# A change to a kernel

A Trainium2 kernel in Tile. Each change is traced through the code before it is run; then its result is given, and at the end why.

## The inputs

From the reference program:

~~~python
D_MODEL = 1024
BATCH = 1
SEQ = 256
DEPTH = 1
N_META = 16
BLOCK = 128
LEAD_PAD = BLOCK - N_META
SB_HEAD_DIM = 64
SB_WIDTH = D_MODEL // 2
SB_HEADS = SB_WIDTH // SB_HEAD_DIM
HG_HEAD_DIM = 128
HG_WIDTH = D_MODEL - SB_WIDTH
HG_HEADS = HG_WIDTH // HG_HEAD_DIM
MIX_WIDTH = SB_WIDTH + HG_WIDTH
IN_SPLITS = [SB_WIDTH, SB_WIDTH, SB_WIDTH, HG_WIDTH, HG_WIDTH, HG_WIDTH, HG_WIDTH]
IN_PROJ_WIDTH = sum(IN_SPLITS)
N_GROUPS = 4
EXPERTS_PER_GROUP = 8
N_EXPERTS = N_GROUPS * EXPERTS_PER_GROUP
TOP_K_IN_GROUP = 2
EXPERT_FF = D_MODEL // 2
MOE_BLOCK = 128
EPS = 1e-6
DEPTH_2 = 2
N_MEM = 256
HEAD_DIM = 64
MAIN_W = 3 * D_MODEL // 4
N_HEADS = MAIN_W // HEAD_DIM
MEM_HEADS = 4
MEM_W = D_MODEL - MAIN_W
MEM_HEAD_DIM = MEM_W // MEM_HEADS
MIX_W = MAIN_W + MEM_W
NSA_KV_HEADS = 1
NSA_KV_W = NSA_KV_HEADS * HEAD_DIM
CMP_LEN = 32
CMP_STRIDE = 16
CMP_HIDDEN = 4 * HEAD_DIM
SLC_BLOCK = 64
SLC_TOPK = 16
WINDOW = 512
NSA_Q_CHUNK = 64
FORCE_SCORE = 1.0e4
MOBA_BLOCK = 256
def setup_inputs(seed=0):
    out = dict(first_inputs(seed))
    for name, value in second_inputs(seed + 1).items():
        if name != "x":
            out[name + "_2"] = value
    return out
def setup_inputs(seed=0):
    import zlib
    import numpy as np
    out = dict(_drawn_inputs(seed))
    spreads = {}
    factors = {'hg_gain': 3.282,
     'g_ffn': 2.777,
     'b_router_group': 7.214,
     'b_router_expert': 6.059,
     'g_final': 2.701,
     'a_cmp_pe_k_2': 8.0,
     'a_cmp_w1_k_2': 3.085,
     'a_cmp_w2_k_2': 3.262,
     'a_cmp_pe_v_2': 6.098,
     'a_w_mem_kv_2': 2.828,
     'b_w_mem_kv_2': 2.88,
     'ffn_conv_b_2': 8.0}
    for name, (base, spread) in spreads.items():
        noise = np.random.default_rng([zlib.crc32(name.encode()), seed]).standard_normal(out[name].shape)
        drawn = base * np.exp(spread * noise) if base else spread * noise
        out[name] = jnp.asarray(drawn.astype(out[name].dtype))
    for name, factor in factors.items():
        out[name] = (out[name] * factor).astype(out[name].dtype)
    return out
~~~

## The kernel

This version passes the check below. Parts that the changes do not touch are left out, as marked.

~~~python
from contextlib import ExitStack
import numpy as np
import concourse.bass as bass
import concourse.tile as tile
from concourse import mybir
F32 = mybir.dt.float32
F32R = mybir.dt.float32r
I32 = mybir.dt.int32
U32 = mybir.dt.uint32
AF = mybir.ActivationFunctionType
ALU = mybir.AluOpType
AX = mybir.AxisListType
PSUM = bass.MemoryType.PSUM
DRAM = bass.MemoryType.DRAM
D = 1024
PA, PB = 24, 6
EPS = 1e-6
LEVELS = (64, 32, 16, 8, 4, 2, 1)
W_OUT = (0, 1, 4, 5, 6, 7, 2, 3)
def shape_consts():
    p = np.arange(128)[:, None] % 64
    j = np.arange(64)[None, :]
    lev = []
    for L in LEVELS[1:]:
        lev.append((p // (2 * L) == j // (2 * L)) & (p % (2 * L) < L) & (j % (2 * L) >= L))
    lev.append(p == j)
    return np.concatenate(lev, axis=1).astype(np.float32)
class Ctx:
    pass
def make(tc, I, out, tap):
    K = Ctx()
    nc = K.nc = tc.nc
    K.tc, K.I, K.out, K.tap = tc, I, out, tap
    def mm(o, a, b, start, stop):
        return nc.tensor.matmul(o, a, b, start=start, stop=stop, skip_group_check=True)
    def bank():
        return K.psp.tile([128, 512], F32, name="ps", tag="ps")
    def wtile():
        return K.ring.tile([128, 4096], F32, name="wt", tag="wt")
    def rpow(dst, src, scale, eps, on=nc.gpsimd):
        n = dst.shape[-1]
        on.tensor_scalar(out=dst, in0=src, scalar1=scale, scalar2=eps, op0=ALU.mult, op1=ALU.add)
        return nc.gpsimd.tensor_tensor(out=dst, in0=dst, in1=K.mhalf[:, 0:n], op=ALU.pow).ins
    def split(src, dims, dst=None, on=nc.vector):
        wh, wl = dst or (K.wsp.tile([128, 1024], F32R, name=n, tag=n) for n in ("wh", "wl"))
        n = 1
        for d in dims:
            n *= d
        wh, wl = [t[:, 0:n].rearrange("p (a b) -> p a b", a=dims[0]) for t in (wh, wl)]
        with ExitStack() as es:
            if K.nbehind:
                K.nbehind -= 1
                for i in K.behind:
                    es.enter_context(tc.issue_after(i))
# ... lines 55 to 64 stand in the diff
    return K
def mixer(K):
    nc, tc, I, tap, mm, bank, rpow, split = K.nc, K.tc, K.I, K.tap, K.mm, K.bank, K.rpow, K.split
    ident, epsr, h = K.ident, K.epsr, K.h
    V = nc.vector
    p1 = ExitStack()
    a0 = p1.enter_context(tc.tile_pool(name="a0", bufs=1))
    p2 = ExitStack()
    a1 = p2.enter_context(tc.tile_pool(name="a1", bufs=1))
    early = ExitStack()
    e1 = early.enter_context(tc.tile_pool(name="e1", bufs=1))
# ... lines 76 to 84 stand in the diff
    prm = e1.tile([24, 128], F32, name="prm")
    rb = a1.tile([33, NH], F32, name="rb")
    oh = e1.tile([33, 384], F32, name="oh")
    V.memset(rb, 1e30)
    w_in = I["w_in"][0].rearrange("(k p) f -> p k f", p=128)
    w_out = I["w_out"][0].rearrange("(k p) f -> p k f", p=128)
    quarters = [w_in[:, :, 512 * s + 128 * c:512 * s + 128 * c + 128] if s not in (2, 5) else
                w_in[:, 2 * c:2 * c + 2, 512 * s:512 * s + 512] for s in (4, 3, 6, 0, 1, 2, 5) for c in range(4)]
    quarters += [w_out[:, k:k + 1] for k in W_OUT]
    qtile = K.wtile()
    views, loads = [], []
    def refill():
        n = len(views)
        if n < len(quarters):
            q = quarters[n]
            v = qtile[:, 1024 * (n % 4):1024 * (n % 4) + 1024].rearrange("p (a b) -> p a b", a=q.shape[1])
            loads.append(nc.sync.dma_start(v, q))
            views.append(v)
    def small(dst, src):
        nc.sync.dma_start(dst, src.rearrange("o (c p) -> (o c) p", p=128))
    refill()
    refill()
    small(prm[0:8], I["lb_logits"])
    refill()
    small(prm[8:12], I["sb_gain"])
    small(prm[12:16], I["hg_gain"])
    small(prm[16:24], I["g_ffn"])
    refill()
    nc.sync.dma_start(rb[0:32], I["rel_bias_2"])
    nc.sync.dma_start(oh, I["c_rel"])
    negtri = a1.tile([128, 128], F32, name="negtri")
    nc.gpsimd.memset(negtri, -1.0)
    nc.gpsimd.affine_select(out=negtri, in_=negtri, pattern=[[-1, 128]], compare_op=ALU.is_ge,
                            fill=0.0, base=0, channel_multiplier=1)
    negone = a1.tile([128, 128], F32, name="negone")
    V.memset(negone, -1.0)
    bd64 = a1.tile([128, 128], F32, name="bd64")
    V.memset(bd64, 0.0)
    V.memset(bd64[0:64, 0:64], 1.0 / 64)
    V.memset(bd64[64:128, 64:128], 1.0 / 64)
    o128 = a1.tile([128, 128], F32, name="o128")
    V.memset(o128, 1.0 / 128)
    ones = a1.tile([128, 128], F32, name="ones")
    V.memset(ones, 1.0)
    metri = a1.tile([128, 128], F32, name="metri")
    V.memset(metri, 0.0)
    am = a1.tile([128, 8, 32], F32, name="am")
    V.memset(am, 0.0)
    def weights():
        for n in range(28):
            v = views[n]
            yield split(v, v.shape[1:], on=nc.gpsimd if n == 0 else V), v
            if n < 20:
                refill()
            if n in (18, 21, 24):
                with tc.issue_after(loads[-1].ins):
                    K.fetch(n // 3 - 5)
        yield None
    stream = weights()
    pend = []
    def parts():
        pend.append(next(stream))
        return pend.pop(0)
    an = e1.tile([128, 2, D], F32, name="an")
    mq = e1.tile([16, D], F32, name="mq")
    ssq, rstd = ([a1.tile([128, 1], F32, name=f"{n}{t}") for t in range(3)] for n in ("ssq", "rstd"))
    V.memset(ssq[2], 1.0)
    gmix = a1.tile([128, 8], F32, name="gmix")
    par = a1.tile([128, 24], F32, name="par")
    sbg = par[:, 8:12]
    hgg = par[:, 12:16]
    ah = a0.tile([128, 8, 272], F32R, name="ah")
    al = a0.tile([128, 8, 272], F32R, name="al")
    ohr = a1.tile([33, 384], F32R, name="ohr")
    def factor(t):
        return rpow(rstd[t], ssq[t], 1.0 / D, EPS, V)
    def scale(t):
        V.tensor_scalar(out=an[:, t], in0=h[:, t], scalar1=rstd[t], scalar2=None, op0=ALU.mult)
    with tc.manual_schedule():
        K.pulse(PA)
# ... lines 165 to 178 stand in the diff
        pend.append(next(stream))
        pss = [bank() for _ in range(8)]
        for t in range(2):
            for k in range(8):
                ks = slice(128 * k, 128 * k + 128)
# ... lines 184 to 193 stand in the diff
                                    in_=negone[32 * j:32 * j + 32, 0:32], pattern=[[-1, 32]],
                                    compare_op=ALU.is_ge, fill=0.0, base=0, channel_multiplier=1)
            nc.gpsimd.affine_select(out=metri[32 * j:32 * j + 32, 32 * j:32 * j + 32],
                                    in_=metri[32 * j:32 * j + 32, 32 * j:32 * j + 32], pattern=[[0, 32]],
                                    compare_op=ALU.is_ge, fill=0.0, base=15, channel_multiplier=-1)
    am_ = nc.gpsimd.tensor_tensor(out=am[:, :, 0:16], in0=ah[:, :, 0:16].bitcast(F32), in1=al[:, :, 0:16].bitcast(F32),
                                  op=ALU.add)
    pp = bank()
    nc.tensor.transpose(pp[:, 0:24], prm, ident[0:24, 0:24])
    V.tensor_copy(par, pp[:, 0:24])
    V.tensor_copy(ohr, oh)
    early.close()
    with tc.issue_after(getattr(am_, "ins", am_)):
        early_loads(K, par[:, 16:24])
    mixh, mixl = ah[:, :, 16:272], al[:, :, 16:272]
    a2 = p2.enter_context(tc.tile_pool(name="a2", bufs=2))
    p3, p4 = ExitStack(), ExitStack()
    a3 = p3.enter_context(tc.tile_pool(name="a3", bufs=1, side="right"))
    a4 = p4.enter_context(tc.tile_pool(name="a4", bufs=1))
    lbx = a1.tile([128, 4], F32, name="lbx")
    lb = a1.tile([128, 4], F32, name="lb")
    omlb = a1.tile([128, 4], F32, name="omlb")
    V.tensor_tensor(out=lbx, in0=par[:, 0:4], in1=par[:, 4:8], op=ALU.subtract)
    nc.scalar.activation(lb, lbx, AF.Sigmoid)
    V.tensor_scalar(out=omlb, in0=lb, scalar1=-1.0, scalar2=1.0, op0=ALU.mult, op1=ALU.add)
    work = [[] for _ in range(11)] + [[lambda: biases(K, a1, rb, ohr)]]
    def fill():
        if work:
            for f in work.pop(0):
                f()
    def proj_T(c0, evac):
        n = 272 - c0
        for c in range(4):
            (wh, wl), _ = parts()
            po = bank()
            for k in range(8):
                mm(po[:, 0:n], wh[:, k], ah[:, k, c0:], k == 0, False)
                mm(po[:, 0:n], wh[:, k], al[:, k, c0:], False, False)
            for k in range(8):
                mm(po[:, 0:n], wl[:, k], ah[:, k, c0:], False, k == 7)
            evac(c, po[:, 0:n])
            fill()
    def proj_N(dst, dstm):
        V.memset(dstm, 0.0)
        po = [bank() for _ in range(2)]
        pm = bank()
        for kp in range(4):
            (wh, wl), wt = parts()
            for kk in range(2):
                k = 2 * kp + kk
                for t in range(2):
                    ts = slice(16 + 128 * t, 144 + 128 * t)
                    mm(po[t], ah[:, k, ts], wh[:, kk], k == 0, False)
                    mm(po[t], al[:, k, ts], wh[:, kk], False, False)
                    mm(po[t], ah[:, k, ts], wl[:, kk], False, k == 7)
                for j in range(4):
                    mm(pm[32 * j:32 * j + 32, 0:128], am[:, k], wt[:, kk, 128 * j:128 * j + 128], k == 0, k == 7)
            refill()
            if kp < 3:
                fill()
        for t in range(2):
            nc.scalar.copy(dst[:, t], po[t])
        for j in range(4):
            V.tensor_copy(dstm[32 * j:32 * j + 32, j], pm[32 * j:32 * j + 32, 0:128])
        fill()
    hk = a3.tile([128, 4, 256], F32, name="hk")
    hkm = a3.tile([128, 4, 16], F32, name="hkm")
    lf = a4.tile([128, 4, 272], F32, name="lf", tag="lf")
    bc = a3.tile([128, 4, 256], F32, name="bc", tag="bc")
    bcm = a3.tile([128, 4, 16], F32, name="bcm")
    hq = a3.tile([128, 4, 256], F32, name="hq")
    sg = a4.tile([128, 4, 256], F32, name="sg", tag="sg")
    def evac_f(c, po):
        s1 = a3.tile([128, 272], F32, name="s1", tag="kq", bufs=2)
        nc.scalar.activation(lf[:, c], po, AF.Sigmoid)
        nc.scalar.activation(s1, po, AF.Sigmoid, scale=-1.0)
        V.tensor_scalar(out=hkm[:, c], in0=s1[:, 0:16], scalar1=omlb[:, c:c + 1], scalar2=None, op0=ALU.mult)
        V.tensor_scalar(out=hk[:, c], in0=s1[:, 16:272], scalar1=omlb[:, c:c + 1], scalar2=None, op0=ALU.mult)
    last = []
    def evac_silu(dst):
        def f(c, po):
            last.append(nc.scalar.activation(dst[:, c], po, AF.Sigmoid))
            V.tensor_tensor(out=dst[:, c], in0=dst[:, c], in1=po, op=ALU.mult)
        return f
    proj_T(0, evac_f)
    proj_T(16, evac_silu(hq))
# ... lines 280 to 285 stand in the diff
    behind.enter_context(tc.issue_after(getattr(tab, "ins", tab)))
    hv = a4.tile([128, 2, 512], F32, name="hv", tag="hv")
    hvm = a4.tile([128, 4, 128], F32, name="hvm")
    kmA = a3.tile([128, 4, 32], F32, name="kmA")
    kmB = a3.tile([128, 4, 32], F32, name="kmB")
    SM = a4.tile([128, 256], F32, name="SM")
    SX = a4.tile([128, 4, 128], F32, name="SX")
    CS = a4.tile([128, 8, 64], F32, name="CS")
    st = {}
    def hg_scan():
        for c in range(4):
            nc.scalar.activation(lf[:, c], lf[:, c], AF.Ln, scale=omlb[:, c:c + 1], bias=lb[:, c:c + 1])
            for (dst, o, n) in ((bcm[:, c], 0, 16), (bc[:, c, 0:128], 16, 128), (bc[:, c, 128:256], 144, 128)):
                V.tensor_tensor_scan(out=dst, data0=ones[:, 0:n], data1=lf[:, c, o:o + n], initial=0.0,
                                     op0=ALU.mult, op1=ALU.add)
    def hg_inter():
        dec = a3.tile([128, 4], F32, name="dec")
        V.memset(kmA, 0.0)
        V.memset(kmB, 0.0)
        em = a3.tile([128, 4, 16], F32, name="em")
        V.tensor_tensor(out=em, in0=bcm[:, :, 15:16].to_broadcast([128, 4, 16]), in1=bcm, op=ALU.subtract)
        nc.scalar.activation(em, em, AF.Exp)
        V.tensor_tensor(out=kmA[:, :, 0:16], in0=hkm, in1=em, op=ALU.mult)
        nc.scalar.activation(dec.unsqueeze(2), bc[:, :, 127:128], AF.Exp)
        V.tensor_tensor(out=kmB[:, :, 0:16], in0=kmA[:, :, 0:16], in1=dec.unsqueeze(2).to_broadcast([128, 4, 16]),
                        op=ALU.mult)
        qi = st["qi"] = a3.tile([128, 4, 256], F32, name="qi", tag="kq", bufs=2)
        nc.scalar.activation(qi, bc, AF.Exp)
        V.tensor_tensor(out=qi, in0=qi, in1=hq, op=ALU.mult)
        kx = st["kx"] = a2.tile([128, 4, 128], F32, name="kx", tag="spe")
        V.tensor_tensor(out=kx, in0=bc[:, :, 127:128].to_broadcast([128, 4, 128]), in1=bc[:, :, 0:128], op=ALU.subtract)
        nc.scalar.activation(kx, kx, AF.Exp)
        V.tensor_tensor(out=kx, in0=kx, in1=hk[:, :, 0:128], op=ALU.mult)
    def hg_inter_mm():
        qi, kx = st["qi"], st["kx"]
        pm = bank()
        for hd in range(4):
            ms = slice(32 * hd, 32 * hd + 32)
            mm(pm[ms, 0:128], kmA[:, hd], qi[:, hd, 0:128], True, False)
            mm(pm[ms, 128:256], kmB[:, hd], qi[:, hd, 128:256], False, True)
        nc.scalar.copy(SM, pm[:, 0:256])
        px = bank()
        for hd in range(4):
            mm(px[:, 128 * hd:128 * hd + 128], kx[:, hd], qi[:, hd, 128:256], True, True)
        nc.scalar.copy(SX, px.rearrange("p (a b) -> p a b", a=4))
    def lev_prep(li):
        def f():
            L = LEVELS[li]
            nb = 1024 // (2 * L)
            kq = st[li] = a3.tile([128, 4, 256], F32, name="kq", tag="kq", bufs=2)
            v = kq.rearrange("p a (b i) -> p (a b) i", i=2 * L)
            b = bc.rearrange("p a (b i) -> p (a b) i", i=2 * L)
            hk3 = hk.rearrange("p a (b i) -> p (a b) i", i=2 * L)
            hq3 = hq.rearrange("p a (b i) -> p (a b) i", i=2 * L)
            V.tensor_tensor(out=v, in0=b, in1=b[:, :, L - 1:L].to_broadcast([128, nb, 2 * L]), op=ALU.subtract)
            nc.scalar.activation(v[:, :, 0:L], v[:, :, 0:L], AF.Exp, scale=-1.0)
            nc.scalar.activation(v[:, :, L:2 * L], v[:, :, L:2 * L], AF.Exp)
            V.tensor_tensor(out=v[:, :, 0:L], in0=v[:, :, 0:L], in1=hk3[:, :, 0:L], op=ALU.mult)
            V.tensor_tensor(out=v[:, :, L:2 * L], in0=v[:, :, L:2 * L], in1=hq3[:, :, L:2 * L], op=ALU.mult)
        return f
    def lev_mm(li):
        def f():
            ka, qa = (st[li], st[li]) if li < 7 else (hk, hq)
            ps = bank()
            for g in range(8):
                blk, hd = g // 4, g % 4
                o = 128 * blk
                if li == 0:
                    mm(ps[0:64, 64 * g:64 * g + 64], ka[:, hd, o:o + 64], qa[:, hd, o + 64:o + 128], True, True)
                else:
                    for j in range(2):
                        ks = slice(o + 64 * j, o + 64 * j + 64)
                        mm(ps[64 * j:64 * j + 64, 64 * g:64 * g + 64], ka[:, hd, ks], qa[:, hd, ks], True, True)
            p3 = ps.rearrange("p (a b) -> p a b", a=8)
            if li == 0:
                S2 = st["S2"] = a4.tile([128, 2, 4, 128], F32, name="S2", tag="lf")
                V.memset(S2[64:128, :, :, 0:64], 0.0)
                nc.scalar.copy(S2[0:64, :, :, 64:128].rearrange("p a b j -> p (a b) j"), p3[0:64])
                V.memset(CS, 0.0)
            else:
# ... lines 366 to 389 left out
    def softplus(z, n):
        e = a2.tile([128, 512], F32, name="spe", tag="spe")[:, 0:n]
        nc.scalar.activation(e, z, AF.Abs)
        nc.scalar.activation(e, e, AF.Exp, scale=-1.0)
        nc.scalar.activation(e, e, AF.Ln, bias=ones[:, 0:1])
        s = a2.tile([128, 512], F32, name="sps", tag="sps", bufs=4)
        V.scalar_tensor_tensor(out=s[:, 0:n], in0=z, scalar=0.0, in1=e, op0=ALU.max, op1=ALU.add)
# ... lines 397 to 477 left out
    def boost(n):
        K.boostp.append((K.boost.enter_context(tc.tile_pool(name=f"boost{len(K.boostp)}", bufs=n, side="right")), n))
    def hg_done():
        p3.close()
        K.boost, K.boostp = ExitStack(), []
# ... lines 483 to 500 left out
    p4.close()
# ... lines 502 to 504 left out
    behind.close()
    p2.close()
# ... lines 507 to 529 left out
    p1.close()
    K.wsp1.close()
def norm_mix(nc, bank, mm, pool, ob, avg, epsr, gains, gate, mixh, mixl, c0):
    sq = pool.tile([128, 512], F32, name="sq", tag="spe")
    nc.scalar.activation(sq, ob, AF.Square)
    def rest():
# ... lines 536 to 539 left out
        nc.scalar.activation(rs, rs, AF.Exp, scale=-0.5)
# ... lines 541 to 547 left out
        nc.vector.tensor_tensor(out=mixl[:, c0:c0 + 2], in0=r3, in1=mixh[:, c0:c0 + 2].bitcast(F32), op=ALU.subtract)
# ... lines 549 to 553 left out
    nc, I = K.nc, K.I
# ... lines 555 to 568 left out
    tiles = []
# ... lines 570 to 593 left out
    K.take, K.fetch = take, fetch
def moe(K):
    nc, tc, I, tap, mm, bank, rpow, take = K.nc, K.tc, K.I, K.tap, K.mm, K.bank, K.rpow, K.take
    ident, h = K.ident, K.h
    wg_d, wu_d, wd_d = (I[n][0] for n in ("w_expert_gate", "w_expert_up", "w_expert_down"))
    es = ExitStack()
    K.sp = K.ctx.enter_context(tc.tile_pool(name="sp", bufs=1))
    mp = es.enter_context(tc.tile_pool(name="mp", bufs=1))
    K.spare = mp
    K.fetch(K.RING + BOOST + 1)
    pre = ExitStack()
    mpre = pre.enter_context(tc.tile_pool(name="mpre", bufs=1))
    V = nc.vector
# ... lines 607 to 615 left out
    ssq = mpre.tile([128, 2], F32, name="mssq")
    rstd = mp.tile([128, 2], F32, name="mrstd")
# ... lines 618 to 620 left out
    for t in range(2):
        for hf in range(2):
            ps = bank()
            for k in range(4):
                nc.tensor.transpose(ps[:, 128 * k:128 * k + 128], h[:, t, 512 * hf + 128 * k:512 * hf + 128 * k + 128], ident)
# ... lines 626 to 630 left out
        nc.scalar.activation(junk, h[:, t], AF.Square, accum_out=ssq[:, t:t + 1])
        rpow(rstd[:, t:t + 1], ssq[:, t:t + 1], 1.0 / D, EPS)
    lg = mpre.tile([128, 2, 36], F32, name="lg")
    HV = [(slice(None), t, slice(512 * hf, 512 * hf + 512)) for t in range(2) for hf in range(2)]
    for o in HV:
        nc.scalar.activation(mh[o], h[o], AF.Copy, scale=rstd[:, o[1]:o[1] + 1])
    for t in range(2):
# ... lines 638 to 640 left out
        V.scalar_tensor_tensor(out=lg[:, t], in0=pl[:, 0:36], scalar=rstd[:, t:t + 1], in1=K.br, op0=ALU.mult, op1=ALU.add)
    tap("lg", lg)
    with tc.issue_after(a.ins):
        K.pulse(10)
    def rest(o):
        V.scalar_tensor_tensor(out=ml[o], in0=h[o], scalar=rstd[:, o[1]:o[1] + 1], in1=mh[o].bitcast(F32),
                               op0=ALU.mult, op1=ALU.subtract)
# ... lines 648 to 651 left out
    V.tensor_reduce(out=gmax, in_=gl, axis=AX.X, op=ALU.max)
    ge = sm("ge", 4)
    V.tensor_tensor(out=ge, in0=gl, in1=gmax.to_broadcast([128, 2, 4]), op=ALU.subtract)
    nc.scalar.activation(ge, ge, AF.Exp)
    pg = sm("pg", 1)
    V.tensor_reduce(out=pg, in_=ge, axis=AX.X, op=ALU.add)
    V.reciprocal(pg, pg)
    gi = sm("gi", 4)
    V.tensor_tensor(out=gi, in0=gl, in1=gmax.to_broadcast([128, 2, 4]), op=ALU.is_lt)
    V.scalar_tensor_tensor(out=gi, in0=gi, scalar=100.0, in1=iota[:, 0:4].unsqueeze(1).to_broadcast([128, 2, 4]),
                           op0=ALU.mult, op1=ALU.add)
    gsel = sm("gsel", 1)
    V.tensor_reduce(out=gsel, in_=gi, axis=AX.X, op=ALU.min)
    goh = sm("goh", 4)
    V.tensor_tensor(out=goh, in0=iota[:, 0:4].unsqueeze(1).to_broadcast([128, 2, 4]), in1=gsel.to_broadcast([128, 2, 4]),
                    op=ALU.not_equal)
    em = sm("em", 32)
    for t in range(2):
        V.scalar_tensor_tensor(out=em[:, t].rearrange("p (g e) -> p g e", g=4),
                               in0=goh[:, t].unsqueeze(2).to_broadcast([128, 4, 8]), scalar=-1e30,
                               in1=el[:, t].rearrange("p (g e) -> p g e", g=4), op0=ALU.mult, op1=ALU.add)
# ... lines 673 to 675 left out
        V.max(out=v8[:, t], in_=em[:, t])
        V.max_index(out=i8[:, t], in_max=v8[:, t], in_values=em[:, t])
# ... lines 678 to 681 left out
    V.tensor_tensor(out=e2, in0=v8[:, :, 1:2], in1=v8[:, :, 0:1], op=ALU.subtract)
    nc.scalar.activation(e2, e2, AF.Exp)
    V.tensor_scalar(out=gt[:, :, 0:1], in0=e2, scalar1=1.0, scalar2=None, op0=ALU.add)
    V.reciprocal(gt[:, :, 0:1], gt[:, :, 0:1])
    V.tensor_tensor(out=gt[:, :, 0:1], in0=gt[:, :, 0:1], in1=pg, op=ALU.mult)
    V.tensor_tensor(out=gt[:, :, 1:2], in0=gt[:, :, 0:1], in1=e2, op=ALU.mult)
# ... lines 688 to 690 left out
        V.tensor_tensor(out=oh4[:, t], in0=iota[:, 0:32].unsqueeze(1).to_broadcast([128, 2, 32]),
                        in1=idx[:, t].unsqueeze(2).to_broadcast([128, 2, 32]), op=ALU.is_equal)
    ohs = sm("ohs", 32)
    V.tensor_tensor(out=ohs, in0=oh4[:, :, 0], in1=oh4[:, :, 1], op=ALU.add)
# ... lines 695 to 700 left out
    with tc.issue_after(a.ins):
        K.pulse(8)
    rk = sm("rk", 64, pool=mp)
    for t in range(2):
        V.tensor_tensor(out=rk[:, t].rearrange("p (j e) -> p j e", j=2), in0=oh4[:, t],
                        in1=pr[:, 32 * t:32 * t + 32].unsqueeze(1).to_broadcast([128, 2, 32]), op=ALU.mult)
    rank = sm("rank", 2)
    V.tensor_reduce(out=rank, in_=rk.rearrange("p t (j e) -> p t j e", j=2), axis=AX.X, op=ALU.add)
    nofit = sm("nofit", 2, pool=mp)
    V.tensor_scalar(out=nofit, in0=rank, scalar1=float(CAP), scalar2=4096.0, op0=ALU.is_ge, op1=ALU.mult)
    slot = mp.tile([128, 2, 2], F32, name="slot")
    V.scalar_tensor_tensor(out=slot, in0=idx, scalar=float(CAP), in1=rank, op0=ALU.mult, op1=ALU.add)
# ... lines 713 to 717 left out
    pre.close()
    ms = ExitStack()
    m2 = ms.enter_context(tc.tile_pool(name="m2", bufs=1))
    def overflow():
# ... lines 722 to 724 left out
        with tc.If(flag != 0):
            with tc.tile_pool(name="ov", bufs=1) as ov:
                mT = [tmp("wh").rearrange("p (k t) -> p k t", k=4) for _ in range(2)]
                for t in range(2):
                    m = tmp("wh")
                    V.tensor_tensor(out=m, in0=mh[:, t].bitcast(F32), in1=ml[:, t].bitcast(F32), op=ALU.add)
                    for k in range(8):
                        ps = bank()
                        nc.tensor.transpose(ps[:, 0:128], m[:, k * 128:(k + 1) * 128], ident)
# ... lines 734 to 760 left out
    def gather(b):
# ... lines 762 to 772 left out
        if b == 0:
            with tc.issue_after(picked.ins):
# ... lines 775 to 783 left out
        for k2 in range(2):
# ... lines 785 to 792 left out
            for kk, c in ((2 * k2, 0), (2 * k2, 1), (2 * k2 + 1, 0), (2 * k2 + 1, 1)):
# ... lines 794 to 797 left out
                else:
                    nc.scalar.activation(xe[:, x], ps[:, 0:256], AF.Copy, scale=K.gfx[:, x:x + 1])
        ps = bank()
        for g in range(2):
            for t in range(2):
                nc.tensor.transpose(ps[:, 256 * g + 128 * t:256 * g + 128 * t + 128], gw[:, t, 128 * g:128 * g + 128], ident)
# ... lines 804 to 808 left out
    V.tensor_reduce(out=cmax, in_=pc[:, 0:32], axis=AX.X, op=ALU.max)
    over = mp.tile([128, 1], I32, name="over")
    V.tensor_scalar(out=over, in0=cmax, scalar1=float(CAP), scalar2=None, op0=ALU.is_gt)
    gov = mp.tile([128, 2, 32], F32, name="gov")
    V.scalar_tensor_tensor(out=nofit, in0=nofit, scalar=1.0 / 4096, in1=gt, op0=ALU.mult, op1=ALU.mult)
    for t in range(2):
        V.tensor_tensor(out=rk[:, t].rearrange("p (j e) -> p j e", j=2), in0=oh4[:, t],
                        in1=nofit[:, t].unsqueeze(2).to_broadcast([128, 2, 32]), op=ALU.mult)
    V.tensor_tensor(out=gov, in0=rk[:, :, 0:32], in1=rk[:, :, 32:64], op=ALU.add)
    cur = None
    for g in range(8):
# ... lines 820 to 832 left out
        if g == 0:
            later_pools(K)
            K.m2b = ms.enter_context(tc.tile_pool(name="m2b", bufs=1, side="right"))
# ... lines 836 to 839 left out
        V.tensor_tensor(out=hs, in0=hs, in1=pgu[1], op=ALU.mult)
        ph = bank()
        for k in range(4):
            nc.tensor.transpose(ph[:, 128 * k:128 * k + 128], hs[:, 128 * k:128 * k + 128], ident)
# ... lines 844 to 877 left out
    def tail(first):
# ... lines 879 to 887 left out
        def square(t, hf):
            A.activation(junk[:, 2 * hf:2 * hf + 2].rearrange("p a b -> p (a b)"), h[:, t, 512 * hf:512 * hf + 512], AF.Square, accum_out=ss[:, t, hf:hf + 1])
# ... lines 890 to 892 left out
        def factor(t):
            f = fr[:, t:t + 1]
            V.scalar_tensor_tensor(out=f, in0=ss[:, t, 1:2], scalar=1.0 / D, in1=ss[:, t, 0:1], op0=ALU.mult, op1=ALU.add)
            K.late = nc.gpsimd.tensor_tensor(out=f, in0=f, in1=K.mhalf[:, 0:1], op=ALU.pow).ins
            V.tensor_scalar(out=dg[:, t, 0:128], in0=ident, scalar1=f, scalar2=None, op0=ALU.mult)
# ... lines 898 to 903 left out
        def gain(ps, n, on):
# ... lines 905 to 909 left out
            else:
                for k in range(4):
                    A.activation(u[:, k], ps[:, 128 * k:128 * k + 128], AF.Copy, scale=g[:, k:k + 1])
# ... lines 913 to 917 left out
        def lo(u, t, hf):
            o = place(t, hf)
            return V.tensor_tensor(out=xl[o], in0=u, in1=xh[o].bitcast(F32), op=ALU.subtract)
        with tc.manual_schedule():
            K.pulse(2)
            down(w, 3, 0)
            K.pulse(2)
# ... lines 925 to 941 left out
            factor(0)
            square(1, 1)
            first[0]()
            K.pulse(5)
            p0, p1 = turn(0, 0), turn(0, 1)
            factor(1)
# ... lines 948 to 951 left out
            K.pulse(5)
# ... lines 953 to 962 left out
        K.behind = [a.ins, b.ins]
        ms.close()
        es.close()
# ... lines 966 to 993 left out
    nc, I, rs = K.nc, K.I, K.rs
    K.wr = rs.tile([128, 8, 36], F32, name="wr")
# ... lines 996 to 999 left out
    K.br = rs.tile([128, 36], F32, name="br")
    nc.gpsimd.dma_start(K.br[:, 0:4], I["b_router_group"].to_broadcast([128, 4]))
    nc.gpsimd.dma_start(K.br[:, 4:36], I["b_router_expert"].to_broadcast([128, 32]))
    K.gfx = K.con.tile([128, 8], F32, name="gfx")
    nc.gpsimd.dma_start(K.gfx.rearrange("p (k c) -> p k c", c=2), I["g_ffn"][0].rearrange("(k p c) -> p k c", p=128, c=2))
    K.gfT = K.con.tile([128, 8], F32, name="gfT")
    nc.vector.tensor_copy(K.gfT, gffT)
    K.pe = rs.tile([32, 128], F32, name="pe")
    nc.gpsimd.dma_start(K.pe[0:16], I["a_cmp_pe_k_2"][0].rearrange("(j l) d -> j (l d)", l=2))
    nc.gpsimd.dma_start(K.pe[16:32], I["a_cmp_pe_v_2"][0].rearrange("(j l) d -> j (l d)", l=2))
    K.cn = rs.tile([128, 2, 128], F32, name="cn")
# ... lines 1011 to 1016 left out
def biases(K, a1, rb, ohr):
    nc, mm, bank = K.nc, K.mm, K.bank
    K.scratch = K.dram.tile([NH, 128, 384], F32, name="skew")
# ... lines 1020 to 1022 left out
    nc.vector.tensor_tensor(out=rl, in0=rb, in1=rh.bitcast(F32), op=ALU.subtract)
    ps = bank()
# ... lines 1025 to 1029 left out
def prepare_small(K):
    nc, bank, ident, con = K.nc, K.bank, K.ident, K.con
    K.swap = con.tile([128, 128], F32, name="swap")
    with K.tc.issue_after(K.late):
        nc.gpsimd.tensor_copy(K.swap[:, 0:64], ident[:, 64:128])
        nc.gpsimd.tensor_copy(K.swap[:, 64:128], ident[:, 0:64])
    ps = bank()
    nc.tensor.transpose(ps[:, 0:32], K.pe, ident[0:32, 0:32])
    for i in range(2):
        nc.tensor.transpose(ps[:, 128 + 128 * i:256 + 128 * i], K.cn[:, i], ident)
    K.peT = con.tile([128, 2, 16], F32, name="peT")
    nc.vector.tensor_copy(K.peT, ps[:, 0:32].rearrange("p (a b) -> p a b", a=2))
    K.cw = con.tile([128, 2, 128], F32, name="cw")
    nc.vector.tensor_copy(K.cw, ps[:, 128:384].rearrange("p (a b) -> p a b", a=2))
def later_pools(K):
    tc, ctx = K.tc, K.ctx
    K.boost.close()
    K.small.close()
    pers = ctx.enter_context(tc.tile_pool(name="pers", bufs=1, side="right"))
    K.wsp = ctx.enter_context(tc.tile_pool(name="wsp", bufs=3, side="right"))
    K.Tn = pers.tile([128, NH, 256], F32, name="Tn")
    K.w2k = pers.tile([128, 2, 2, 64], F32, name="w2k")
    K.w2v = pers.tile([128, 2, 64], F32, name="w2v")
    K.sel = pers.tile([128, 64], F32, name="sel")
    K.kmT = [pers.tile([128, 2, 256], F32, name=f"kmT{i}") for i in range(2)]
    K.vm = [pers.tile([128, 2, 256], F32, name=f"vm{i}") for i in range(2)]
def prepare_mem(K, mn):
    nc, mm, bank, split, I = K.nc, K.mm, K.bank, K.split, K.I
    m2 = K.spare.tile([128, 2, 8, 256], F32R, name="mem2", tag="st")
    K.memh, K.meml = m2[:, 0], m2[:, 1]
    transpose_split(K, mn, K.memh, K.meml)
    def mem_kv(w, i):
        ps = bank()
# ... lines 1063 to 1065 left out
        ps = bank()
# ... lines 1067 to 1079 left out
    K.mem_kv = mem_kv
def transpose_split(K, src, dh, dl):
    nc = K.nc
    for k2 in range(4):
        ps = K.bank()
        for kk in range(2):
            for t in range(2):
                k = 2 * k2 + kk
                nc.tensor.transpose(ps[:, 256 * kk + 128 * t:256 * kk + 128 * t + 128], src[:, t, k * 128:(k + 1) * 128],
                                    K.ident)
        p3 = ps.rearrange("p (a b) -> p a b", a=2)
        nc.scalar.copy(dh[:, 2 * k2:2 * k2 + 2], p3)
        nc.vector.tensor_tensor(out=dl[:, 2 * k2:2 * k2 + 2], in0=p3, in1=dh[:, 2 * k2:2 * k2 + 2].bitcast(F32),
                                op=ALU.subtract)
def dense_T(K, w, xh, xl, out, parts=None):
# ... lines 1095 to 1099 left out
def second(K, tail):
    nc, tc, I, tap, mm, bank, split, rpow = K.nc, K.tc, K.I, K.tap, K.mm, K.bank, K.split, K.rpow
    ident, h, Tn = K.ident, K.h, K.Tn
    V = nc.vector
# ... lines 1104 to 1114 left out
    def inorder(v, s):
        with tc.issue_after(lds[-1].ins):
# ... lines 1117 to 1129 left out
    xh, xl, fr = tail((lambda: nc.scalar.copy(wh, wa),
                       lambda: V.tensor_tensor(out=wl, in0=wa, in1=wh.bitcast(F32), op=ALU.subtract)))
    es = ExitStack()
    K.lnp = es.enter_context(tc.tile_pool(name="lnp", bufs=1, side="right"))
    s2 = es.enter_context(tc.tile_pool(name="s2", bufs=2))
    def first_rest():
        gfin = K.lnp.tile([128, D], F32, name="gfin", tag="lng")
        with tc.issue_after(K.late):
# ... lines 1138 to 1149 left out
    def ln_rest(gb, bb, t):
        with tc.issue_after(K.late):
            nc.gpsimd.tensor_tensor(out=h[:, t], in0=h[:, t], in1=gb, op=ALU.mult)
            nc.gpsimd.tensor_tensor(out=h[:, t], in0=h[:, t], in1=bb, op=ALU.add)
    def layer_norm(po, gT, bT, ahead):
        ln = ExitStack()
        lp = ln.enter_context(tc.tile_pool(name="lp", bufs=4))
# ... lines 1157 to 1165 left out
        def z(t):
            for hf in range(2):
                s = h[:, t, HF[hf]]
                V.tensor_scalar(out=s, in0=s, scalar1=mv[t][:, 0:1], scalar2=rs[t], op0=ALU.subtract, op1=ALU.mult)
        def tr(t, hf):
            ps = bank()
            for k in range(4):
                nc.tensor.transpose(ps[:, 128 * k:128 * k + 128], h[:, t, 512 * hf + 128 * k:512 * hf + 128 * k + 128], ident)
            return ps
        def gain(ps, hf, on):
            u = lp.tile([128, 4, 128], F32, name="lnu", tag="lnu")
            for k in range(4):
# ... lines 1178 to 1182 left out
                else:
                    nc.scalar.activation(u[:, k], ps[:, 128 * k:128 * k + 128], AF.Identity, scale=g, bias=b)
# ... lines 1185 to 1187 left out
        def hi(u, t, hf, on=None):
            return (on.tensor_copy if on else nc.scalar.copy)(xh[place(t, hf)], u)
        def lo(u, t, hf, on=V):
            o = place(t, hf)
            return on.tensor_tensor(out=xl[o], in0=u, in1=xh[o].bitcast(F32), op=ALU.subtract)
        ahead()
        A = nc.scalar
        with tc.manual_schedule():
# ... lines 1196 to 1201 left out
            K.pulse(7)
# ... lines 1203 to 1209 left out
            K.pulse(8)
# ... lines 1211 to 1213 left out
            K.late = lo(u1, 0, 1, nc.gpsimd).ins
# ... lines 1215 to 1219 left out
        K.behind = [a.ins, b.ins]
        K.nbehind = 2
        ln.close()
    def final_norm(po, gb, bb):
        ov = K.out.rearrange("(t p) d -> p t d", p=128)
        for t in range(2):
# ... lines 1226 to 1234 left out
            for hs in HF:
                s = h[:, t, hs]
                V.scalar_tensor_tensor(out=s, in0=s, scalar=mv[:, 0:1], in1=gb[:, hs], op0=ALU.subtract, op1=ALU.mult)
                V.scalar_tensor_tensor(out=s, in0=s, scalar=rs, in1=bb[:, hs], op0=ALU.mult, op1=ALU.add)
                nc.sync.dma_start(ov[:, t, hs], s)
    def natural(po, parts, first, last, t):
        ts = slice(128 * t, 128 * t + 128)
        for hf in range(2):
            for ah, al, wh, wl in parts:
                mm(po[t][hf], ah[:, ts], wh[:, hf], first, False)
                mm(po[t][hf], al[:, ts], wh[:, hf], False, False)
                mm(po[t][hf], ah[:, ts], wl[:, hf], False, last and ah is parts[-1][0])
    tiles = {}
# ... lines 1248 to 1263 left out
    def layer(i, before):
        ls = ExitStack()
        at = ls.enter_context(tc.tile_pool(name="at", bufs=1))
        a2 = ls.enter_context(tc.tile_pool(name="at2", bufs=2))
        start = ExitStack()
        if i == 0:
            for ins in K.behind:
                start.enter_context(tc.issue_after(ins))
# ... lines 1272 to 1280 left out
        def o_pair(c, ps):
            nc.scalar.copy(mixh[:, c], ps)
            V.tensor_tensor(out=mixl[:, c], in0=ps, in1=mixh[:, c].bitcast(F32), op=ALU.subtract)
# ... lines 1284 to 1296 left out
        def mem_scores(c):
# ... lines 1298 to 1304 left out
            for u in range(2):
                V.tensor_reduce(out=mn[:, u], in_=z[u].rearrange("p (t m) -> p t m", t=2), axis=AX.X, op=ALU.min)
                for t in range(2):
                    nc.scalar.activation(P[u][:, t], z[u][:, 256 * t:256 * t + 256], AF.Exp, scale=-1.0,
                                         bias=mn[:, u, t:t + 1], accum_out=sm[:, u, t:t + 1])
# ... lines 1310 to 1314 left out
        def mem_values(c):
            P = units["m", c]
            PT = []
            for u in range(2):
                pt = bank()
                for mt in range(2):
                    for t in range(2):
                        o = 256 * mt + 128 * t
                        nc.tensor.transpose(pt[:, o:o + 128], P[u][:, t, 128 * mt:128 * mt + 128], ident)
# ... lines 1324 to 1353 left out
        def exps(c):
# ... lines 1355 to 1360 left out
            for u, b, t, z, n, j0 in tiles:
                o = P[u][:, b, 128 * t:128 * t + n]
                V.tensor_tensor_reduce(out=o, in0=z[u][:, n * b:n * b + n], in1=Tn[:, 2 * c + u, j0:j0 + n], scale=1.0,
                                       scalar=3e38, op0=ALU.add, op1=ALU.min, accum_out=mn[:, u, b, t:t + 1])
                nc.scalar.activation(o, o, AF.Exp, scale=-1.0, bias=mn[:, u, b, t:t + 1], accum_out=sm[:, u, b, t:t + 1])
# ... lines 1366 to 1377 left out
        def values(c, between=lambda part: None):
            P = units[c][0]
            ob = units["o", c] = bank()
            for b in range(nbr):
                PT = []
                for u in range(2):
                    pt = bank()
                    for x in range(3):
                        nc.tensor.transpose(pt[:, 128 * x:128 * x + 128], P[u][:, b, 128 * x:128 * x + 128], ident)
# ... lines 1387 to 1418 left out
        if i == 0:
# ... lines 1420 to 1423 left out
            with tc.issue_after(lds[-1].ins):
# ... lines 1425 to 1430 left out
            def dense2(a, o):
# ... lines 1432 to 1435 left out
                V.tensor_tensor(out=wl.rearrange("p (k b f) -> p k b f", k=8, b=2), in0=v,
                                in1=wh.bitcast(F32).rearrange("p (k b f) -> p k b f", k=8, b=2), op=ALU.subtract)
# ... lines 1438 to 1473 left out
            start.close()
# ... lines 1475 to 1480 left out
            for t in range(2):
                nc.tensor.transpose(pt[:, 128 * t:128 * t + 128], vT[:, 128 * t:128 * t + 128], ident)
# ... lines 1483 to 1486 left out
            for t in range(2):
                nc.tensor.transpose(pg[:, 36 * t:36 * t + 36], gT[:, 128 * t:128 * t + 128], ident[0:36, 0:36])
# ... lines 1489 to 1548 left out
            for t in range(2):
                n, j0 = (7, 159) if t == 0 else (15, 31)
                pt = bank()
                for g3 in range(3):
                    nc.tensor.transpose(pt[:, 128 * g3:128 * g3 + 128], zc[:, g3, 128 * t:128 * t + 128], ident)
# ... lines 1554 to 1562 left out
                V.tensor_tensor(out=P, in0=mn.unsqueeze(2).to_broadcast([128, NH, n]), in1=P, op=ALU.subtract)
# ... lines 1564 to 1574 left out
            for g3 in range(3):
                for t in range(2):
                    o = 256 * (g3 % 2) + 128 * t
                    nc.tensor.transpose(pcs[g3 // 2][:, o:o + 128],
                                        Pc[:, t, 4 * g3:4 * g3 + 4].rearrange("p h n -> p (h n)"), ident)
# ... lines 1580 to 1660 left out
        ls.close()
        layer_norm(po, K.cw[:, i, 88:96], K.cw[:, i, 96:104], lambda: ffn_ahead(i))
        return lngb
    def ffn(i, before):
        fs = ExitStack()
        s3 = fs.enter_context(tc.tile_pool(name="s3", bufs=2))
# ... lines 1667 to 1676 left out
        with tc.manual_schedule():
# ... lines 1678 to 1681 left out
            for f in range(NF + 1):
# ... lines 1683 to 1685 left out
                if prev is not None:
# ... lines 1687 to 1691 left out
                    V.tensor_tensor(out=gl, in0=c, in1=gh.bitcast(F32), op=ALU.subtract)
# ... lines 1693 to 1725 left out
        fs.close()
# ... lines 1727 to 1731 left out
    before = None
    for i in range(2):
        before = layer(i, before)
        before = ffn(i, before)
    es.close()
def build(tc, I, out, tap=None):
    ctx = ExitStack()
    K = make(tc, I, out, tap or (lambda name, ap: None))
    nc = tc.nc
    with ctx:
        con = K.con = ctx.enter_context(tc.tile_pool(name="con", bufs=1))
        K.RING = 4
        K.ring = ctx.enter_context(tc.tile_pool(name="ring", bufs=K.RING))
        K.psp = ctx.enter_context(tc.tile_pool(name="psp", bufs=8, space=PSUM))
        K.dram = ctx.enter_context(tc.tile_pool(name="dr", bufs=1, space=DRAM))
        K.h = con.tile([128, 2, D], F32, name="h")
        K.ident = con.tile([128, 128], F32, name="ident")
        nc.gpsimd.memset(K.ident, 1.0)
        nc.gpsimd.affine_select(out=K.ident, in_=K.ident, pattern=[[1, 128]], compare_op=ALU.is_equal,
                                fill=0.0, base=0, channel_multiplier=-1)
        K.epsr = con.tile([128, 1], F32, name="epsr")
        nc.vector.memset(K.epsr, EPS)
        K.mhalf = con.tile([128, 4], F32, name="mhalf")
        nc.gpsimd.memset(K.mhalf, -0.5)
        K.ctx = ctx
        K.wsp1 = ExitStack()
        K.wsp = K.wsp1.enter_context(tc.tile_pool(name="wsp1", bufs=3))
        K.small = ExitStack()
        K.rs = K.small.enter_context(tc.tile_pool(name="rs", bufs=1, side="right"))
        mixer(K)
        second(K, moe(K))
_INS = [
    'x', 'meta_tokens', 'lb_logits', 'g_mix', 'w_in', 'sb_gain', 'hg_gain', 'w_out', 'g_ffn', 'w_router_group',
# ... lines 1765 to 1785 left out
~~~

## The check

Each version is built for the chip and then run in the instruction-level simulator with its race detector on. The run must end, and the outputs must be finite and agree with the reference within bounds. A version can fail by a data race, a semaphore race, a deadlock, NaN or inf, wrong values, a read of memory that it has not written, or a refusal by the build. The simulator fills memory that was never written with NaN and refuses most reads of bytes that still belong to an earlier tile. Tile gives a tile its slot at its first write; tiles of one tag take their slots in the order in which the code first writes them, while other ready work may be reordered; a deadlock over slots is found when the kernel is built.

## Change 1, to the kernel above

~~~diff
--- before.py
+++ after.py
@@ -55,10 +55,10 @@
             nc.scalar.copy(wh, src)
             on.tensor_tensor(out=wl, in0=src, in1=wh.bitcast(F32), op=ALU.subtract)
         return wh, wl
-    def pulse(n):
-        ps = bank()
+    def pulse(n, ps=None):
+        ps = ps or bank()
         for _ in range(n):
-            mm(ps[:, 0:128], K.ident, K.ident, True, True)
+            mm(ps[:, 384:512], K.ident, K.ident, True, True)
     K.nbehind = 0
     K.pulse = pulse
     K.mm, K.bank, K.wtile, K.rpow, K.split = mm, bank, wtile, rpow, split
@@ -76,9 +76,9 @@
     meta = e1.tile([16, D], F32, name="meta")
     xin = I["x"][0].rearrange("(t p) d -> p t d", p=128)
     nc.sync.dma_start(h[:, 0], xin[:, 0])
+    nc.scalar.dma_start(meta, I["meta_tokens"])
     nc.scalar.dma_start(h[:, 1], xin[:, 1])
     nc.scalar.preload_act_table_set("sigmoid_and_others")
-    nc.sync.dma_start(meta, I["meta_tokens"])
     expert_stream(K)
     gm = e1.tile([8, 128], F32, name="gm")
     nc.sync.dma_start(gm, I["g_mix"].rearrange("o (c p) -> (o c) p", p=128))
@@ -165,14 +165,13 @@
         V.tensor_tensor_reduce(out=mq, in0=meta, in1=meta, scale=1.0, scalar=0.0, op0=ALU.mult, op1=ALU.add,
                                accum_out=ssq[2][0:16])
         factor(2)
+        for t in range(2):
+            nc.scalar.activation(an[:, t], h[:, t], AF.Square, accum_out=ssq[t])
+        factor(0)
+        V.tensor_scalar(out=meta, in0=meta, scalar1=rstd[2][0:16], scalar2=None, op0=ALU.mult)
         pp = bank()
         nc.tensor.transpose(pp[:, 0:8], gm, ident[0:8, 0:8])
-        K.pulse(PB)
-        for t in range(2):
-            nc.scalar.activation(an[:, t], h[:, t], AF.Square, accum_out=ssq[t])
         V.tensor_copy(gmix, pp[:, 0:8])
-        V.tensor_scalar(out=meta, in0=meta, scalar1=rstd[2][0:16], scalar2=None, op0=ALU.mult)
-        factor(0)
         scale(0)
         K.late = factor(1)
         scale(1)
@@ -184,10 +183,15 @@
                 if t == 0:
                     nc.tensor.transpose(pss[k][:, 0:16], meta[:, ks], ident[0:16, 0:16])
                 nc.tensor.transpose(pss[k][:, 16 + 128 * t:144 + 128 * t], an[:, t, ks], ident)
+            if t == 0:
+                K.pulse(PB, pss[7])
         for k in range(8):
-            nc.scalar.activation(ah[:, k], pss[k][:, 0:272], AF.Copy, scale=gmix[:, k:k + 1])
-            V.scalar_tensor_tensor(out=al[:, k], in0=pss[k][:, 0:272], scalar=gmix[:, k:k + 1],
-                                   in1=ah[:, k].bitcast(F32), op0=ALU.mult, op1=ALU.subtract)
+            a = nc.scalar.activation(ah[:, k], pss[k][:, 0:272], AF.Copy, scale=gmix[:, k:k + 1])
+            b = V.scalar_tensor_tensor(out=al[:, k], in0=pss[k][:, 0:272], scalar=gmix[:, k:k + 1],
+                                       in1=ah[:, k].bitcast(F32), op0=ALU.mult, op1=ALU.subtract)
+    begun = ExitStack()
+    for i in (a, b):
+        begun.enter_context(tc.issue_after(i.ins))
     with tc.issue_after(K.late):
         for j in range(4):
             nc.gpsimd.affine_select(out=metri[32 * j:32 * j + 32, 32 * j:32 * j + 32],
@@ -280,6 +284,7 @@
     proj_T(16, evac_silu(sg))
     cmk = a3.tile([128, 7, 64], F32, name="cmk")
     nc.sync.dma_start(cmk, I["c_lev"].rearrange("p (l j) -> p l j", l=7))
+    begun.close()
     with tc.issue_after(getattr(last[-1], "ins", last[-1])):
         tab = nc.scalar.preload_act_table_set("natural_log_exp_and_others")
     behind = ExitStack()
~~~

### Trace

1. The diff, hunk by hunk.
- Hunk 1: `pulse` takes an optional `ps` through `ps = ps or bank()` and writes columns 384:512 instead of 0:128. It touches every `K.pulse` call and tag "ps" (8 slots).
- Hunk 2: the `meta` load moves from the sync queue to the scalar queue, ahead of `h[:, 1]`.
- Hunk 3: the two Squares, `factor(0)` and the scaling of `meta` move ahead of `pp = bank()`. `K.pulse(PB)` leaves this place, and one "ps" tile goes with it.
- Hunk 4: `K.pulse(PB, pss[7])` follows the t == 0 transposes. The evacuations are named `a` and `b`. The stack `begun` opens `issue_after` on both.
- Hunk 5: `begun.close()` comes after the `cmk` load.

2. Hunk 1, calls without `ps`. `None or bank()` gives a new tile as before. `ps[:, 384:512]` is 128 fp32 columns, bytes 1536 to 2047 of a [128, 512] tile: inside one bank and equal in shape to `ident.T @ ident`. These tiles have no reader.

3. Hunk 1, the call with a tile. `pss[7] or bank()` takes the truth value of a tile. The class is not printed, so the outcome is not shown by the lines. There are three cases.
- Truthy: `pss[7]` is used, see step 6.
- An exception from the truth test: the build stops.
- Falsy: a ninth "ps" tile is made while eight are live. It needs the release of `pss[0]`, which needs the t == 1 transposes that follow it in the manual order, so the slots deadlock.
An object with no truth method is truthy, and one with a length of 128 is truthy too. No printed line points to the two failing cases.

4. Hunk 2. Is the transfer legal on the scalar queue? It is a plain copy into an F32 tile, the same queue carries `h[:, 1]`, and the Trainium skill page "DMA: Bandwidth & Descriptors" lists ACT as a hardware-generated issuer for plain transfers. The first reader is `V.tensor_tensor_reduce(out=mq, in0=meta, in1=meta, ...)`, which gets its wait on the transfer's completion from the tile's access history, not from queue position.

5. Hunk 3, order of values.
- `rstd[2]` is written by `factor(2)` before `V.tensor_scalar(out=meta, ..., scalar1=rstd[2][0:16])`, and that scaling still follows the reduce that reads the raw `meta`.
- `ssq[0]` and `ssq[1]` are written by the Squares before `factor(0)` and `factor(1)`.
- `scale(0)` overwrites `an[:, 0]` after its Square and reads `rstd[0]` after `factor(0)`.
- `gmix` is written by `V.tensor_copy(gmix, pp[:, 0:8])`, after the transpose and before the evacuations.
Each producer precedes its consumer in code order, so the manual order holds no cycle on vector, scalar or gpsimd. Slots: the PA tile takes one, `pp` one, then `pss[0..7]` need eight. The PA tile is released after its 24 matmuls, and `pp` after the `gmix` copy, which precedes every `pss` write in the code. All eight are obtainable.

6. Hunk 4, columns of `pss[7]`.
- t == 0, k == 7: columns 0:16 from `meta`, columns 16:144 from `an[:, 0]`.
- pulse: six matmuls into 384:512, each with start and stop set.
- t == 1, k == 7: columns 144:272.
- readers: `pss[k][:, 0:272]`.
The pulse range does not meet 0:272. Does the start flag harm columns 0:144? The Trainium skill page "PSUM — Partial Sum Buffer" states that a first matmul clears the written-bits of the whole bank and leaves the data readable. Columns 0:144 are complete and nothing accumulates onto them. The t == 1 transpose lands on columns whose bits are clear, so it overwrites with or without its own start flag. The values read are those of the passing version. All writers of this bank are full-row TensorE instructions, whose PSUM writes land in issue order by the same page; the K=16 `meta` transpose and the full-row transpose after it are an unchanged pair. The scalar and vector reads come later in the code on the same tile and wait on its TensorE writes, including the pulse.

7. `begun`, scalar side. `a` is the k == 7 activation. Each scalar instruction traced until `begun.close()` gets an ordering edge behind it: the `lb` sigmoid, the `split` copies, `evac_f`, `evac_silu` and the transfer that `biases` issues on the scalar queue. Does `a` depend on any of them? It reads `pss[7]` and `gmix` and writes `ah[:, 7]`, all produced earlier in the code. The first `split` copy, from `pend.append(next(stream))`, is traced before `a` and gets no edge. Every edge points from a later instruction back to `a`.

8. `begun`, vector side. `b` reads `pss[7]`, `gmix` and `ah[:, 7]`. Behind it go the `par` and `ohr` copies, the `gfT` copy, `lbx`, `omlb`, the `wl` subtractions, the evacuations and the vector instructions of `biases`. The second `pp = bank()` needs a slot freed by `pss[0]`, released after the k == 0 pair, which precedes `b`. Could the edge starve tag "wh"/"wl" (3 slots)? Split 0 holds one. Split 1 waits for `a` and `b`, which need none of these slots. `a.ins` and `b.ins` follow the use `K.behind = [a.ins, b.ins]`, where results of scalar and vector calls carry `.ins`; the lines making those are left out.

9. Nesting. `begun` opens two contexts. Inside them `with tc.issue_after(K.late)`, the `am_` block and the `K.fetch` block at n == 18 open and close in order. Counting `parts()`: three `proj_T` calls give 12 calls, so n reaches 12 by `begun.close()`, and the n == 18 block lies after it. The generator never yields inside a `with`. `early.close()` closes a pool, not an ordering context, and the passing code closes `p4` while `behind` is open in the same way; pool `e1` is released by its accessors, which are unchanged. `begun.close()` runs before the `last[-1]` block and before `behind`, so ordering contexts unwind last-in first-out.

10. Removed waits. The old pulse tile had no readers, so no wait on data goes with it. The table preload in hunk 5 still follows `last[-1]`, which itself follows `a`.

11. Weighing. No traced step reaches a fault. The riskiest new access is the pulse into the live bank `pss[7]`, closed by `mm(ps[:, 384:512], ...)` lying outside the columns read by `pss[k][:, 0:272]`. The remaining risks are the truth test in `ps or bank()` and a simulator refusal to read columns 0:144 after the bits are cleared; the t == 1 transposes share these banks with earlier columns already, and the data stays readable on the chip. The forecast is a pass.

Verdict before the run: it passes the check (chance of passing: 80 in 100).

### Result

The version passed the check.

## Why change 1 passed

A near version deadlocked:

~~~text
DeadlockException: Deadlock detected!
Tile ps_212 (needed by I-213, InstMatmult from kernel.py::35) is waiting for a slot of tag 'ps' (without tag= or offset=, a tile's tag is its name) of pool 'psp' (bufs=8); all of that tag's slots are held by ps_188, ps_189, ps_190, ps_191, ps_192, ps_193, ps_194, ps_195.
If the tiles on a line above must be live at the same time, raise bufs= for their tag or give some of them another tag.
  line 1787, in kernel: with tile.TileContext(nc) as tc:
~~~

From that version to this one:

~~~diff
--- before.py
+++ after.py
@@ -56,8 +56,8 @@
             on.tensor_tensor(out=wl, in0=src, in1=wh.bitcast(F32), op=ALU.subtract)
         return wh, wl
-    def pulse(n):
-        ps = bank()
+    def pulse(n, ps=None):
+        ps = ps or bank()
         for _ in range(n):
-            mm(ps[:, 0:128], K.ident, K.ident, True, True)
+            mm(ps[:, 384:512], K.ident, K.ident, True, True)
     K.nbehind = 0
     K.pulse = pulse
@@ -185,5 +185,5 @@
                 nc.tensor.transpose(pss[k][:, 16 + 128 * t:144 + 128 * t], an[:, t, ks], ident)
             if t == 0:
-                K.pulse(PB)
+                K.pulse(PB, pss[7])
         for k in range(8):
             a = nc.scalar.activation(ah[:, k], pss[k][:, 0:272], AF.Copy, scale=gmix[:, k:k + 1])
~~~

The fragile place is `K.pulse(PB, pss[7])`, issued between the t == 0 and t == 1 transposes while `pss = [bank() for _ in range(8)]` holds all eight slots of tag "ps" in `psp` (`bufs=8`).

The near version called `K.pulse(PB)` there, so `ps = bank()` asked for a ninth tile. Its message states the rule: `ps_212`, needed by the matmul I-213, waits for a slot held by `ps_188` to `ps_195`, eight tiles numbered in a row, which are `pss[0..7]`: the 16 numbers between 195 and 212 match the 16 transposes at t == 0. Each is released only after its evacuation reads `pss[k][:, 0:272]`, which needs the t == 1 transposes, and those stand behind the pulse under `tc.manual_schedule()`. Tile finds this while building, so no program resulted.

`ps = ps or bank()` with `pss[7]` passed in takes no new slot. Before the change the same pulse took its own tile ahead of `pss`, and that tile was released after its six matmuls.

The columns matter too: 0:128 would have overwritten the `meta` and `an[:, 0]` transposes in 0:144 (not run). `ps[:, 384:512]` lies outside 0:272. The Trainium skill page "PSUM — Partial Sum Buffer" states that a starting matmul clears the bank's written-bits and keeps its data; nothing accumulates onto 0:144 afterwards.

The trace in hindsight. The forecast was right. Step 3 worked out that a ninth "ps" tile at this point deadlocks, and step 6 showed 384:512 disjoint from 0:272; these two decided it. Two statements are false, and neither touched the result. Step 6 calls all writers of the bank full-row, but the `meta` transpose with `ident[0:16, 0:16]` uses 16 rows, as the same sentence goes on to say; the pulse is full-row and follows the full-row transpose of `an[:, 0]`. Step 9 first lists the `K.fetch` block at n == 18 as inside `begun`; its own count, n == 12 at `begun.close()`, puts that block after it.

Step 3 rested on the unprinted tile class, and step 8 on left-out lines for `.ins`. The pass settles both: `pss[7] or bank()` took `pss[7]`, since the other path is the near version's deadlock, and `a.ins` and `b.ins` built. It also settles step 11's doubt: the simulator accepted the read of columns 0:144 after the pulse cleared the bits. On the chip that point rests on the PSUM page, not on this run.

To carry over. When a warm-up matmul is moved into a stretch with a fixed issue order, count the live tiles of its PSUM tag at that point against `bufs`. If it reuses a live bank, check that its columns miss every column read and that no accumulation is open there.
